# A change to a kernel

A Trainium2 kernel in raw Bass. Each change is traced through the code before it is run; then its result is given, and at the end why.

## The inputs

From the reference program:

~~~python
D_MODEL = 1024
BATCH = 1
SEQ = 512
DEPTH = 2
HEAD_DIM = 64
D_MIX = D_MODEL
D_FF = 2816
PLE_DIM = 256
ROPE_THETA = 10000.0
LN_EPS = 1e-5
RMS_EPS = 1e-6
NEG_INF = -1e30
LOG_FLOOR = 1e-30
ATTN_QBLK = 128
NSA_WIDTH = D_MIX // 4
NSA_HEADS = NSA_WIDTH // HEAD_DIM
NSA_KV = 1
CMP_LEN = 32
CMP_STRIDE = 16
CMP_HID = 256
SEL_BLOCK = 64
SEL_TOPN = 16
SEL_FORCE = 1e4
NSA_WINDOW = 512
NSA_QBLK = SEL_BLOCK
SWA_WIDTH = D_MIX // 4
SWA_HEADS = SWA_WIDTH // HEAD_DIM
SWA_KV = 2
SWA_WINDOW = 128
HGRN_WIDTH = D_MIX // 2
HGRN_HEADS = 4
HGRN_DIM = HGRN_WIDTH // HGRN_HEADS
HGRN_CHUNK = 64
N_IN = (NSA_WIDTH + 6 * NSA_KV * HEAD_DIM + 3 * NSA_HEADS
        + SWA_WIDTH + 2 * SWA_KV * HEAD_DIM + 4 * HGRN_WIDTH)
kernel_name = 'hybrid_nsa_swa_hgrn2_macaron_deepnorm'
_drawn_inputs = setup_inputs
def setup_inputs(seed: int = 0) -> dict:
    key = jax.random.key(seed)
    ks = jax.random.split(key, 20)
    f32 = jnp.float32
    beta = (8.0 * DEPTH) ** -0.25
    def nrm(k, shape, scale):
        return jax.random.normal(k, shape, f32) * scale
    return {
        'x': nrm(ks[0], (BATCH, SEQ, D_MODEL), 1.0),
        'p': nrm(ks[1], (DEPTH, BATCH, SEQ, PLE_DIM), 1.0),
        'ln_g': 1.0 + nrm(ks[2], (DEPTH, 3, D_MODEL), 0.02),
        'ln_b': nrm(ks[3], (DEPTH, 3, D_MODEL), 0.02),
        'ffn_w_gu': nrm(ks[4], (DEPTH, 2, D_MODEL, 2 * D_FF), D_MODEL ** -0.5),
        'ffn_w_down': nrm(ks[5], (DEPTH, 2, D_FF, D_MODEL), beta * D_FF ** -0.5),
        'w_in': nrm(ks[6], (DEPTH, D_MODEL, N_IN), D_MODEL ** -0.5),
        'w_out': nrm(ks[7], (DEPTH, D_MIX, D_MODEL), beta * D_MIX ** -0.5),
        'cmp_pos': nrm(ks[8], (DEPTH, CMP_LEN, HEAD_DIM), 0.1),
        'cmp_k_w1': nrm(ks[9], (DEPTH, CMP_LEN * HEAD_DIM, CMP_HID), (CMP_LEN * HEAD_DIM) ** -0.5),
        'cmp_k_w2': nrm(ks[10], (DEPTH, CMP_HID, HEAD_DIM), CMP_HID ** -0.5),
        'cmp_v_w1': nrm(ks[11], (DEPTH, CMP_LEN * HEAD_DIM, CMP_HID), (CMP_LEN * HEAD_DIM) ** -0.5),
        'cmp_v_w2': nrm(ks[12], (DEPTH, CMP_HID, HEAD_DIM), CMP_HID ** -0.5),
        'swa_sinks': nrm(ks[13], (DEPTH, SWA_HEADS), 0.5),
        'hgrn_lb_raw': nrm(ks[14], (DEPTH, HGRN_WIDTH), 0.1),
        'hgrn_norm_g': 1.0 + nrm(ks[15], (DEPTH, HGRN_WIDTH), 0.02),
        'ple_w': nrm(ks[16], (DEPTH, PLE_DIM, D_MODEL), beta * PLE_DIM ** -0.5),
        'ple_gate_w': nrm(ks[17], (DEPTH, D_MODEL, D_MODEL), D_MODEL ** -0.5),
        'ple_gate_b': nrm(ks[18], (DEPTH, D_MODEL), 0.02),
    }
def setup_inputs(seed=0):
    import zlib
    import numpy as np
    out = dict(_drawn_inputs(seed))
    spreads = {}
    factors = {'cmp_pos': 7.947,
     'cmp_k_w1': 4.628,
     'cmp_k_w2': 4.836,
     'swa_sinks': 8.0,
     'hgrn_lb_raw': 4.548,
     'hgrn_norm_g': 8.0,
     'ple_gate_b': 8.0}
    for name, (base, spread) in spreads.items():
        noise = np.random.default_rng([zlib.crc32(name.encode()), seed]).standard_normal(out[name].shape)
        drawn = base * np.exp(spread * noise) if base else spread * noise
        out[name] = __import__('jax').numpy.asarray(drawn.astype(out[name].dtype))
    for name, factor in factors.items():
        out[name] = (out[name] * factor).astype(out[name].dtype)
    return out
~~~

## The kernel

This version passes the check below. Parts that the changes do not touch are left out, as marked.

~~~python
from contextlib import ExitStack
import numpy as np
import concourse.bass as bass
from concourse import mybir
F32 = mybir.dt.float32
F32R = mybir.dt.float32r
BF16 = mybir.dt.bfloat16
ALU = mybir.AluOpType
ACT = mybir.ActivationFunctionType
AX = mybir.AxisListType
P = 128
D_MODEL, SEQ, DEPTH, D_FF, PLE_DIM = 1024, 512, 2, 2816, 256
HEAD_DIM, NSA_HEADS, SWA_HEADS, HGRN_HEADS = 64, 4, 4, 4
# ... lines 14 to 17 left out
QT = SEQ // P
# ... lines 19 to 24 left out
SCALE = HEAD_DIM ** -0.5
# ... lines 26 to 29 left out
LEVELS, FINE = 7, 4
T_Q, T_CMP, T_KK, T_VV, T_GATE, T_SQ, T_SK, T_SV, T_HQ, T_HF, T_HI, T_HG = 0, 2, 3, 4, 5, 6, 8, 9, 10, 14, 18, 22
C_ID, C_BAND, C_CAUSAL, C_CMP = (P * k for k in range(4))
# ... lines 33 to 40 left out
def shape_constants():
# ... lines 42 to 45 left out
    c[:, C_CAUSAL:C_CAUSAL + P] = np.where(k <= q, 0.0, MASKED)
# ... lines 47 to 63 left out
def build(nc, x, p, ln_g, ln_b, ffn_w_gu, ffn_w_down, w_in, w_out, cmp_pos, cmp_k_w1, cmp_k_w2, cmp_v_w1,
          cmp_v_w2, swa_sinks, hgrn_lb_raw, hgrn_norm_g, ple_w, ple_gate_w, ple_gate_b, consts_d, rope_d, out):
    with ExitStack() as whole:
# ... lines 67 to 72 left out
        ps = whole.enter_context(nc.psum_tensor("banks", [P, 8, 512], F32))
# ... lines 74 to 77 left out
        ident_b = place(low, "ident_b", [P, 2 * P], BF16)
# ... lines 79 to 94 left out
        SIZE = {"y_raw": (2, 4, 2), "y_ok": (DT - 1, DT - 2, DT - 1), "m0_mm": 1, "squared": (DT - 1, DT - 2, DT - 1), "sq_used": (DT - 1, 0, DT - 1), "pair_sum": 1, "acc": (DT - 4, DT - 5, DT - 4),
# ... lines 96 to 108 left out
                "half_done": DT, "s_ready": 24, "nb_ready": 24, "exp_done": 24, "p_norm": 24, "pt_ready": 24,
# ... lines 110 to 115 left out
        def upto(name, i, n):
            size = SIZE[name]
            if isinstance(size, int):
                return sems[name], size * i + n
            return sems[name], (i // len(size)) * sum(size) + sum(size[:i % len(size)]) + n
# ... lines 121 to 125 left out
        def piece_of(w, layer, k0, kt, c0, n=P):
            return w[layer].rearrange("(t p) n -> p t n", p=P)[:, k0:k0 + kt, c0:c0 + n]
# ... lines 128 to 132 left out
        DOWN = ((0, 8), (8, 8), (16, 6))
        CMP_PIECES = 8
        for layer in range(DEPTH):
            for half in range(2):
# ... lines 137 to 140 left out
                for j in range(DT):
                    for k0, kt in DOWN:
                        add(piece_of(ffn_w_down[layer], half, k0, kt, j * P), kt)
# ... lines 144 to 197 left out
        def split_hi(act, n):
            if n >= TOTAL:
                return
            c = split_at[n]
            act.wait_ge(raw_in[c % RAW], arrived(c))
            if n >= SPLIT:
                act.wait_ge(sems["mm_done"], n - SPLIT + 1)
            act.activation(part_view(whi, n), raw_view(c).rearrange("p k n -> p (k n)"), ACT.Copy).then_inc(sems["hi_done"], 1)
        def split_lo(dve, n):
            if n >= TOTAL:
                return
            dve.wait_ge(sems["hi_done"], n + 1)
            dve.tensor_tensor(part_view(wlo, n), raw_view(split_at[n]).rearrange("p k n -> p (k n)"), part_view(whi, n),
                              ALU.subtract).then_inc(sems["lo_done"], 1)
# ... lines 212 to 217 left out
        def multiply(pe, n, bank, hi, lo, first=True, last=True, ks=None, ready=None, finish=True):
            kt = stream[split_at[n]][1]
            ks = range(kt) if ks is None else ks
            pe.wait_ge(sems["lo_done"], n + 1)
            slot = n % SPLIT
            for i, k in enumerate(ks):
                if ready:
                    ready(k)
                mm = three(pe, ps[:, bank, :], whi[:, slot, k, :], wlo[:, slot, k, :], hi(k), lo(k),
                           first and i == 0, last and i == len(ks) - 1)
# ... lines 228 to 246 left out
        HALVES = (slice(0, SEQ // 2), slice(SEQ // 2, SEQ))
        def multiply_halves(pe, n, banks, i, behind=None):
# ... lines 249 to 287 left out
        def root_act(act, i, h):
# ... lines 289 to 291 left out
            act.activation(shift[:, cols], shift[:, cols], ACT.Exp, scale=-0.5).then_inc(sems["r_out"], 1)
        def tile_act(act, i, h, j):
# ... lines 294 to 298 left out
            act.activation(xhi[:, j, cols], xT[:, j, cols], ACT.Identity, bias=b, scale=g).then_inc(sems[x_hi], 1)
            act.activation(xT[:, j, cols], xT[:, j, cols], ACT.Identity, bias=b, scale=g).then_inc(sems[affine], 1)
# ... lines 301 to 315 left out
            dve.tensor_tensor(xT[:, j, cols], xT[:, j, cols], ps[:, (6, 7)[h], cols], ALU.subtract).then_inc(sems["dve_step"], 1)
# ... lines 317 to 320 left out
            dve.wait_ge(sems["dve_step"], centred)
# ... lines 322 to 374 left out
        def ffn_pe(pe, layer, half):
# ... lines 376 to 383 left out
            def last_tile(part, bank, cols, ks):
                k0 = DOWN[part][0]
                slot = (last + part) % SPLIT
                for k in ks:
                    mm = three(pe, ps[:, bank, cols], whi[:, slot, k, :], wlo[:, slot, k, :], hhi[:, k0 + k, cols], hlo[:, k0 + k, cols],
                               k0 + k == 0, k0 + k == FT - 1)
# ... lines 390 to 395 left out
            for j in range(DT - 1):
                for part, (k0, kt) in enumerate(DOWN):
                    if part == 0 and j >= 2:
                        pe.wait_ge(*(upto("y_raw", i, j - 1) if j < 4 else upto("y_ok", i, j - 1)))
                    if j == 0 and part < 2:
                        pe.wait_ge(*upto("h_lo", f, k0 + kt))
                    def ready(k):
                        pe.wait_ge(*upto("h_lo", f, k0 + k + 1))
                    multiply(pe, n0 + UP + 3 * j + part, 4 + j % 2, lambda k: hhi[:, k0 + k, :], lambda k: hlo[:, k0 + k, :],
# ... lines 405 to 446 left out
        def ffn_act(act, layer, half):
# ... lines 448 to 456 left out
            for s in range(3, UP + 3 * DT):
# ... lines 458 to 461 left out
                for n in ahead(s) if s < UP + 3 * DT - 2 else ():
                    split_hi(act, n0 + n)
# ... lines 464 to 490 left out
            split_hi(act, following + 1)
            tile_act(act, i, 0, 0)
            split_hi(act, following + 2)
            tile_act(act, i, 0, 1)
            tile_act(act, i, 0, 2)
            if half:
                split_hi(act, following + 3)
# ... lines 498 to 502 left out
            for j in range(DT):
                tile_act(act, i, 1, j)
                if j == 4:
                    split_hi(act, following + 3 + half)
            if half:
                act.preload_act_table_set("silu_and_others")
        def ffn_dve(dve, layer, half):
# ... lines 510 to 526 left out
            for s in range(3, UP + 3 * DT):
# ... lines 528 to 535 left out
                for n in ahead(s) if s < UP + 3 * DT - 2 else ():
                    split_lo(dve, n0 + n)
# ... lines 538 to 566 left out
            split_lo(dve, following + 1)
# ... lines 568 to 572 left out
            split_lo(dve, following + 2)
            low_dve(dve, i, 0, 1)
            evict_half(1)
            tiles_dve(dve, i, a, 2 if half else 3, 4.0 * LN_EPS, lambda: split_lo(dve, following + 3) if half else None,
                      lambda: split_lo(dve, following + 3 + half))
# ... lines 578 to 600 left out
        def embed_pe(pe, layer, at_, tiles):
# ... lines 602 to 606 left out
            for j in tiles:
# ... lines 608 to 611 left out
                m = whole_.index(j)
# ... lines 613 to 670 left out
        def ple_act(act, layer):
            n0 = first_of["ple", layer]
            piece = (1, 2, 3, 5, 6, 7, 9, 10)
            def sigm(j):
# ... lines 675 to 677 left out
                act.activation(gate[:, j % 2, :], ps[:, G_BANK[j], :], ACT.Tanh, scale=0.5,
# ... lines 679 to 683 left out
            for j in range(3):
                sigm(j)
                split_hi(act, n0 + 5 + j)
            split_hi(act, n0 + 8)
            for j in range(3, 6):
                sigm(j)
                split_hi(act, n0 + 6 + j)
            split_hi(act, n0 + 12)
            sigm(6)
            split_hi(act, n0 + 13)
            if layer < DEPTH - 1:
# ... lines 695 to 699 left out
                split_hi(act, n0 + 14)
            else:
                for j in range(4):
                    out_tile(act, j)
                for h, cols in enumerate(HALVES):
# ... lines 705 to 709 left out
                    act.activation(gate[:, 1, cols], ps[:, LAST_BANK[h], cols], ACT.Tanh, scale=0.5,
# ... lines 711 to 715 left out
        def ple_dve(dve, layer):
# ... lines 717 to 726 left out
            for j in range(3):
                combine(j)
                split_lo(dve, n0 + 5 + j)
            split_lo(dve, n0 + 8)
            for j in range(3, 6):
                combine(j)
                split_lo(dve, n0 + 6 + j)
            split_lo(dve, n0 + 12)
            combine(6)
            split_lo(dve, n0 + 13)
            if layer < DEPTH - 1:
# ... lines 738 to 742 left out
                split_lo(dve, n0 + 14)
# ... lines 744 to 756 left out
        proj = place(at_m, "proj", [P, 22, SEQ])
# ... lines 758 to 789 left out
        prob = [lev[:, 4:6, :], lev[:, 6:8, :], lev[:, 2:4, :]]
# ... lines 791 to 797 left out
        H, STEPS, FIRST_STEP, N_IN = HGRN_HEADS, HGRN_HEADS * QT, 7, 26
# ... lines 799 to 804 left out
        def projected(eng, layer, tile):
            eng.wait_ge(*chunk_out(layer, ORDER.index(tile)))
# ... lines 807 to 813 left out
        def chunk_tile(s):
            return gate_of(ORDER[s] - T_HG) if ORDER[s] >= T_HG else proj[:, ORDER[s], :]
# ... lines 816 to 831 left out
        def tokens(c):
            return slice(c * P, (c + 1) * P)
        def fours(b):
            return slice(32 * b, 32 * b + 32)
        def half(hh):
            return slice(64 * hh, 64 * hh + 64)
# ... lines 838 to 845 left out
        def blocks_of(kv):
            return proj[:, BLK[kv], :].rearrange("p (l n) -> p l n", n=32)
        def w_cmp(c):
            return raw[:, c % RAW, :, :].rearrange("p k n -> p (k n)").rearrange("p (a m) -> p a m", m=CMP_HID)
        def in_pe(pe, layer):
            i, n0 = mix_of(layer)
            def values_turned(h):
# ... lines 853 to 855 left out
                for c in range(QT):
                    mm = pe.transpose(ps[:, 4, tokens(c)], proj[:, T_HI + h, tokens(c)], ident[:])
                mm.then_inc(sems["b4_mm"], 1)
            def products(n):
# ... lines 860 to 875 left out
                keys, queries = proj[:, T_HF + h, tok], proj[:, T_HQ + h, tok]
# ... lines 877 to 882 left out
                elif h + 1 < H:
                    values_turned(h + 1)
                else:
                    pe.wait_ge(*upto("b4_out", layer, 4 * H))
                    projected(pe, layer, T_VV)
                    for c in range(QT):
                        mm = pe.transpose(ps[:, 4, tokens(c)], proj[:, T_VV, tokens(c)], ident[:])
# ... lines 890 to 911 left out
            def behind(h, k):
                if (h, k) == (0, 0):
                    second_mean(pe, 3 * layer)
                    second_squares(pe, 3 * layer, 3)
            multiply_halves(pe, n0, (0, 1, 2), 3 * layer, behind)
            for s in range(3, N_IN):
                if s == N_IN - 2:
                    pe.wait_ge(*upto("blk_done", layer, 2))
                    for e in range(3):
                        eighth(pe, layer, e)
                if s == N_IN - 1:
# ... lines 923 to 928 stand in the diff
                if s > 3:
                    pe.wait_ge(*chunk_out(layer, 2 if s == 4 else s - 2))
                multiply(pe, n0 + s, chunk_bank(s), lambda k: xhi[:, k, :], lambda k: xlo[:, k, :])
                n = s - FIRST_STEP
                if s == 4:
                    pe.wait_ge(*upto("misc_in", layer, 16 * 3))
                    pe.transpose(ps[:, 7, 0:CMP_LEN], pos2, ident[0:CMP_LEN, 0:CMP_LEN]).then_inc(sems["pos_turned"], 1)
                if n == -1:
                    values_turned(0)
                if 1 <= n <= STEPS:
                    outputs(n - 1)
                for h in range(H - 1):
# ... lines 941 to 944 left out
                if s == LATE + 1:
                    pe.wait_ge(*upto("o_raw", layer, H))
                    projected(pe, layer, T_SV)
                    for c in range(QT):
                        mm = pe.transpose(ps[:, 6, tokens(c)], proj[:, T_SV, tokens(c)], ident[:])
                    mm.then_inc(sems["sv_turned"], 1)
        def in_act(act, layer):
# ... lines 952 to 958 left out
            def part(h, k):
                if k == 0:
# ... lines 961 to 963 left out
                    then(act, "act", act.activation(lsp[:], proj[:, T_HF + h, :], ACT.Abs))
                    then(act, "act", act.activation(lsp[:], lsp[:], ACT.Exp, scale=-1.0))
                    act.activation(lsp[:], lsp[:], ACT.Ln, bias=1.0).then_inc(sems["a0"], 1)
                if k == 1:
                    act.wait_ge(*upto("d0", layer, h + 1))
                    act.activation(proj[:, T_HF + h, :], karg[:], ACT.Exp, scale=-1.0, bias=hgp[:, layer, 1, h:h + 1])
                    then(act, "act", act.activation(lsg[:], lsg[:], ACT.Abs))
                    then(act, "act", act.activation(lsg[:], lsg[:], ACT.Exp, scale=-1.0))
                    act.activation(lsg[:], lsg[:], ACT.Ln, bias=1.0).then_inc(sems["a1"], 1)
                if k == 2:
                    act.wait_ge(*upto("d2", layer, h + 1))
                    act.wait_ge(*upto("p2", layer, h + 1))
                    for l0, l1 in ((0, 4), (4, LEVELS)):
                        l2 = lev[:, LEVELS * (h % 2) + l0:LEVELS * (h % 2) + l1, :].rearrange("p l n -> p (l n)")
                        act.activation(l2, l2, ACT.Exp).then_inc(sems["lev_exp"], 1)
                    act.activation(kd_of(h), kd_of(h), ACT.Exp)
                    act.activation(dec[:, h % 2, :], cum[:, :].rearrange("p (c n) -> p c n", n=P)[:, :, P - 1], ACT.Exp)
                    act.activation(qd_of(h), cum[:], ACT.Exp).then_inc(sems["a2"], 1)
# ... lines 982 to 994 left out
            def other_half(r):
                projected(act, layer, ROPE[r][0])
                if r == 0:
                    act.wait_ge(*upto("lev_exp", layer, 2 * H))
                if r >= 2:
                    act.wait_ge(*upto("rope_out", layer, r - 1))
                for b in range(4):
                    to, of = slice(32 * b, 32 * b + 32), slice(32 * (b ^ 1), 32 * (b ^ 1) + 32)
                    act.activation(rope_t[r % 2][to, :], proj[of, ROPE[r][0], :], ACT.Copy).then_inc(sems["rope_swap"], 1)
            out(0)
            out(2)
            for s in range(3, N_IN + 1):
# ... lines 1007 to 1011 left out
                for m in ahead(s):
                    if m < N_IN and not split_before(n - 1):
                        split_hi(act, n0 + m)
                if 0 <= n < STEPS and c == 2:
                    keys_out(n)
                if split_before(n):
                    split_hi(act, n0 + s + 4)
                if -4 <= n < STEPS and c < 3 and h + 1 < H and n != -2:
# ... lines 1020 to 1028 left out
                for g in range(H):
                    if n == squares_step(g):
# ... lines 1031 to 1033 left out
                        act.activation(rms[:], proj[:, T_HI + g, :], ACT.Square).then_inc(sems["sq_done"], 1)
                    if n == squares_step(g) + 1 and g < 3:
                        root(act, layer, g)
                if s == LATE + 2:
                    act.wait_ge(*upto("sv_turned", layer, 1))
                    act.activation(v_tok[:, 1].rearrange("p c d -> p (c d)"), ps[:, 6, :], ACT.Copy).then_inc(sems["sv_out"], 1)
                if s in ROPE_STEPS:
                    other_half(ROPE_STEPS.index(s))
                for r, src, dst in ((2, T_SK, T_SK_SWAP), (5, T_KK, T_KK_SWAP)):
                    if s == ROPE_STEPS[r] + (1 if r == 5 else 3):
                        act.wait_ge(*upto("rope_out", layer, r + 1))
                        for hh in range(2):
                            act.activation(proj[half(1 - hh), dst, :], proj[half(hh), src, :], ACT.Copy).then_inc(sems["swapped"], 1)
                if s == N_IN - 1:
# ... lines 1048 to 1053 stand in the diff
            act.activation(rms[:], rms[:], ACT.Exp, scale=-0.5).then_inc(sems["rs_act"], 1)
        def in_dve(dve, layer):
            i, n0 = mix_of(layer)
            def out(s):
                dve.wait_ge(sems["mm_done"], n0 + s + 1)
                dve.tensor_copy(chunk_tile(s), ps[:, chunk_bank(s), :]).then_inc(sems["out_dve"], 1)
            def part(h, k):
                z = proj[:, T_HF + h, :]
                log_lb, one_m, lb = (hgp[:, layer, q, h:h + 1] for q in range(3))
                if k == 0:
                    dve.wait_ge(*upto("a0", layer, h + 1))
                    if h:
# ... lines 1066 to 1089 left out
                if k == 3:
                    projected(dve, layer, T_HQ + h)
                    for lv in range(LEVELS):
# ... lines 1093 to 1095 left out
                        dve.tensor_tensor(r, r, pairs(proj[:, T_HQ + h, :], lv, 1), ALU.mult)
                    dve.wait_ge(*upto("a2", layer, h + 1))
                    dve.tensor_tensor(qd_of(h), qd_of(h), proj[:, T_HQ + h, :], ALU.mult).then_inc(sems["d3"], 1)
# ... lines 1099 to 1109 left out
            def choose(n):
# ... lines 1111 to 1113 left out
                for lv in range(FINE + 1, -1, -1):
                    chosen = hmask[:, tokens(lv)].bitcast(mybir.dt.int32)
                    one, all_ = ps[:, 3, tokens(3 if lv > FINE else 0)], att[:, n % 2, :]
                    if lv < FINE:
                        chosen, all_ = (pairs(v, lv, 1) for v in (chosen, all_))
                        one = ps[:, 2, P * lv:P * lv + 64].rearrange("p (a m) -> p a m", m=1 << lv)
                    d = dve.copy_predicated(all_, chosen, one)
# ... lines 1121 to 1123 left out
            def rotate(r):
                src, dst = (proj[:, t, :] for t in ROPE[r])
# ... lines 1126 to 1132 left out
            def cut_blocks(kv):
# ... lines 1134 to 1137 left out
                full = proj[half(kv), T_CMP, :]
                for s_ in range(2):
                    for up in range(2):
                        src = full[:, 16 * up:16 * up + 16 * N_CMP].rearrange("p (n l s) -> p s l n", l=8, s=2)[:, s_]
                        pos = pos_t[half(kv), 16 * up:16 * up + 16].rearrange("p (l s) -> p s l", s=2)[:, s_]
                        d = dve.tensor_tensor(blocks_of(kv)[half(s_), 8 * up:8 * up + 8, 0:N_CMP], src,
                                              pos[:, :, None].broadcast_to([64, 8, N_CMP]), ALU.add)
                d.then_inc(sems["blk_done"], 1)
            out(1)
            for s in range(3, N_IN + 1):
                n, h, c = s - FIRST_STEP, (s - FIRST_STEP) // QT, (s - FIRST_STEP) % QT
                if by_dve(s - 1) and s > 3:
                    out(s - 1)
                if s - 1 in ROPE_STEPS:
# ... lines 1152 to 1157 stand in the diff
                if -4 <= n < STEPS and h + 1 < H:
                    part(h + 1, c)
                if 1 <= n <= STEPS and (n - 1) % QT < QT - 1:
                    keep_state(n - 1)
                if n == 0:
                    dve.wait_ge(*upto("misc_in", layer, 16 * 3))
                    dve.wait_ge(*upto("made", layer, 3))
                if 0 <= n < STEPS:
                    choose(n)
                for g in range(H):
                    if n == QT * g + QT:
                        dve.wait_ge(*upto("pv_done", layer, n))
                        dve.tensor_copy(proj[:, T_HI + g, :], ps[:, 6, :]).then_inc(sems["o_raw"], 1)
                    if n == squares_step(g) + 1:
                        dve.wait_ge(*upto("ms_mm", layer, g + 1))
                        dve.tensor_scalar(var[:], ps[:, 7, :], float(D_MODEL // P), RMS_EPS, ALU.mult, ALU.add).then_inc(sems["ms_out"], 1)
                    if n == squares_step(g) + 2 and g < 3:
                        scaled_head(dve, layer, g)
                if s == 5:
                    dve.wait_ge(*upto("pos_turned", layer, 1))
                    dve.tensor_copy(pos_t[:], ps[:, 7, 0:CMP_LEN]).then_inc(sems["pos_out"], 1)
                if s in (LATE - 2, LATE - 1):
                    cut_blocks(s - LATE + 2)
                if s == LATE + 1:
                    gated(dve, layer, 0)
                    gated(dve, layer, 1)
# ... lines 1184 to 1189 stand in the diff
            then(dve, "dve", dve.tensor_tensor(var[:], var[:], rms[:], ALU.mult))
            then(dve, "dve", dve.scalar_tensor_tensor(out=var[:], in0=var[:], scalar=-0.5, in1=rms[:], op0=ALU.mult, op1=ALU.mult))
            then(dve, "dve", dve.scalar_tensor_tensor(out=var[:], in0=var[:], scalar=1.5, in1=rms[:], op0=ALU.add, op1=ALU.mult))
            dve.scalar_tensor_tensor(out=o, in0=var[:], scalar=par[:, PNG + H * layer + g:PNG + H * layer + g + 1], in1=o,
                                     op0=ALU.mult, op1=ALU.mult).then_inc(sems["o_done"], 1)
        def open_gates(dve, layer):
            dve.wait_ge(*upto("gates_in", layer, 1))
            then(dve, "dve", dve.tensor_scalar(gates[:], gates[:], 0.5, 0.5, ALU.mult, ALU.add))
            then(dve, "dve", dve.tensor_scalar(anyv[:], c_mat(C_CMP, 1), -1.0, None, ALU.is_ge))
            g0 = gates[:, 0, :].rearrange("p (h b) -> p b h", b=3)[:, 0]
            then(dve, "dve", dve.tensor_scalar(g0, g0, anyv[:, 0:1], None, ALU.mult))
        def gated(dve, layer, h):
            dve.wait_ge(*chunk_out(layer, ORDER.index(T_HG + h)))
            dve.wait_ge(*upto("o_done", layer, h + 1))
            dve.tensor_tensor(proj[:, T_HI + h, :], proj[:, T_HI + h, :], gate_of(h), ALU.mult).then_inc(sems["hg_gated"], 1)
        def in_pool(pool, layer):
# ... lines 1206 to 1211 left out
            for h in range(H):
# ... lines 1213 to 1224 left out
        def mix_sp(sp, state, layer):
# ... lines 1226 to 1229 left out
            for hh in range(2):
                sp.dma_start(pos2[:, half(hh)], cmp_pos[layer]).then_inc(sems["misc_in"], 16)
            load_until(sp, state, split_at[n0 + 12])
            for hh in range(2):
                sp.dma_start(w2k[:, :, half(hh)], cmp_k_w2[layer].rearrange("(t p) n -> p t n", p=P)).then_inc(sems["aux_in"], 16)
            sp.dma_start(w2v[:], cmp_v_w2[layer].rearrange("(t p) n -> p t n", p=P)).then_inc(sems["aux_in"], 16)
            load_until(sp, state, split_at[n0 + 22])
            sp.wait_ge(*upto("d1", layer, H))
            sp.wait_ge(*upto("a1", layer, H))
            sp.dma_start(cos[:], rope_d[:, 0:SEQ]).then_inc(sems["rope_in"], 16)
            sp.dma_start(sin[:], rope_d[:, SEQ:2 * SEQ]).then_inc(sems["rope_in"], 16)
            load_until(sp, state, split_at[n0 + N_IN + DT + KH - 1] + 1)
        SWA, SLC, WIN = range(3)
        SWA_N, GROUPS = 2 * QT, 4
        units = [(SWA, g, i, max(i - 1, 0)) for g in range(2) for i in range(QT)]
        units += [(kind, g, i, 0) for g in range(2) for i in range(QT) for kind in (SLC, WIN)]
        UNITS = len(units)
        ENDS = (QT - 1, 2 * QT - 1, 4 * QT - 1, 6 * QT - 1)
        GROUP_TILE = (2, 3, 0, 1)
        KH = DT // 2
        ATT_BANK = (2, 3, 0, 1, 4, 5, 2, 3)
# ... lines 1251 to 1261 stand in the diff
        def c_mat(c, n=P):
            return mask_b[:, c - C_MASK:c - C_MASK + n]
        def turned_both(n):
            return ps[:, 4, :].rearrange("p (h n) -> p h n", h=2)[:, :, 0:width(n)]
        def value_of(kind, g, c):
            if kind == SWA:
                return v_tok[:, 1, c, 64 * g:64 * g + 64]
            u = kind - SLC
# ... lines 1270 to 1287 stand in the diff
                if kind == SWA:
# ... lines 1289 to 1304 stand in the diff
                then(dve, "dve", dve.scalar_tensor_tensor(out=m2, in0=m2, scalar=SCALE, in1=two_sinks, op0=ALU.mult, op1=ALU.max))
                dve.tensor_tensor(es, two_sinks, m2, ALU.subtract)
                dve.tensor_scalar(nb2, m2, -1.0, None, ALU.mult).then_inc(sems["nb_ready"], 1)
            else:
                dve.tensor_scalar(nb2, m2, -SCALE, None, ALU.mult).then_inc(sems["nb_ready"], 1)
        def exponentials(act, layer, n):
            kind, w_ = units[n][0], width(n)
            act.wait_ge(*upto("nb_ready", layer, n + 1))
            if n == 1:
                act.wait_ge(*upto("c_mm", layer, STEPS))
            if n == 2:
                act.wait_ge(*upto("hg_gated", layer, H))
# ... lines 1317 to 1323 stand in the diff
            one = cmp_at[layer, e]
            pe.wait_ge(raw_in[one % RAW], arrived(one))
            for k in range(2):
                for kv in range(2):
                    mm = pe.matmul(ps[fours(2 * k + kv), 5, 0:CMP_HID], blocks_of(kv)[:, 2 * e + k, :], w_cmp(one)[:, 2 * kv + k, :],
                                   start=(e == 0), stop=(e == CMP_PIECES - 1))
            mm.then_inc(sems["cmp_mm"], 1)
        def heads_pe(pe, layer):
            i_norm, n0 = mix_of(layer)
            w0 = n0 + N_IN
            def evicted(n):
                pe.wait_ge(*upto("ev_act", layer, n + 1))
            def turn(n):
# ... lines 1337 to 1343 left out
                for hh in range(2):
                    b, c0 = (4, 2 * P * hh) if units[n][0] == SWA else (4 + hh, 0)
                    for c in range(width(n) // P):
                        mm = pe.transpose(ps[:, b, c0 + c * P:c0 + (c + 1) * P], prob[n % 3][:, hh, tokens(c)], ident[:])
                mm.then_inc(sems["pt_ready"], 1)
            def values(n):
                kind, g, i, k0 = units[n]
# ... lines 1351 to 1353 left out
                elif n - 1 in ENDS:
                    pe.wait_ge(*upto("o_lo", layer, ENDS.index(n - 1) + 1))
                blocks = width(n) // P
                for c in range(blocks):
                    for hh in range(2):
                        mm = pe.matmul(ps[half(hh), 6, tokens(i)], value_of(kind, g, k0 + c), prob_t[:, n % 3, hh, tokens(c)],
                                       start=(c == 0 and (kind == SWA or (kind == SLC and i == 0))),
                                       stop=(kind == SWA and c == blocks - 1))
                if n in ENDS[2:]:
                    pe.wait_ge(*upto("pct_out", layer, 1))
                    for i4 in range(QT):
                        for hh in range(2):
                            mm = pe.matmul(ps[half(hh), 6, tokens(i4)], vc[:, (2 * i4 + hh) % 4, :], pt_cmp[:, tokens(2 * g + i4 // 2)],
                                           start=False, stop=(i4 == QT - 1))
                mm.then_inc(sems["v_done"], 1)
            def compressed(n):
                for e in CMP_TURNS.get(n, ()):
                    eighth(pe, layer, e)
                if n == GATE_TURN:
                    pe.wait_ge(*upto("b4_out", layer, 4 * H + 1))
                    projected(pe, layer, T_GATE)
                    for c in range(QT):
                        mm = pe.transpose(ps[:, 4, 32 * c:32 * c + 32], proj[0:32, T_GATE, tokens(c)], ident[0:32, 0:32])
# ... lines 1377 to 1392 left out
                if n == SC_TURN:
                    pe.wait_ge(*upto("kc_out", layer, 6))
                    masks = c_mat(C_CMP, QT * NC).rearrange("p (i z n) -> p i z n", z=1, n=NC).broadcast_to([P, QT, 2, NC])
                    for g in range(2):
                        pe.matmul(ps[:, 7, g * 2 * QT * NC:(g + 1) * 2 * QT * NC], ident_b[:, 0:P], masks, start=True, stop=False)
                        for i in range(QT):
                            o = ps[:, 7, (g * QT + i) * 2 * NC:(g * QT + i + 1) * 2 * NC]
                            mm = pe.matmul(o, proj[:, T_Q + g, tokens(i)], kc[:, :, :].rearrange("p s n -> p (s n)"), start=False, stop=(i == QT - 1))
# ... lines 1401 to 1407 left out
            def chunk(n):
                c = CHUNK_TURNS.index(n)
                if c == 0:
                    pe.wait_ge(*upto("ms_out", layer, H))
                elif n == SC_TURN + 1:
                    pe.wait_ge(*upto("sc_sub", layer, 1))
                elif n == PCT_TURN + 1:
                    pe.wait_ge(*upto("pct_out", layer, 1))
                else:
                    pe.wait_ge(*upto("half_done", layer, c))
                def head_there(k):
                    pe.wait_ge(*upto("hg_lo", layer, k + 1))
                multiply(pe, w0 + c, 7, lambda k: xhi[:, KH + k, :], lambda k: xlo[:, KH + k, :], ready=None if c else head_there)
            def att_piece(a, ks, bank, first=True, last=True):
                n, k0 = w0 + DT + a % KH, KH * (a // KH)
                slot = n % SPLIT
                pe.wait_ge(sems["lo_done"], n + 1)
                for i, k in enumerate(ks):
                    mm = three(pe, ps[:, bank, :], whi[:, slot, k0 + k, :], wlo[:, slot, k0 + k, :], xhi[:, k, :], xlo[:, k, :],
                               first and i == 0, last and i == len(ks) - 1)
                if last:
                    mm.then_inc(sems["mm_done" if k0 else "att_mm"], 1)
            def att_half(a, h, bank):
                n = w0 + DT + a - KH
# ... lines 1432 to 1437 left out
            def squared(h, j):
                if j < DT - 2:
                    pe.wait_ge(*upto("squared", i_norm, j + 1))
                else:
                    pe.wait_ge(*upto("sq_half", i_norm, 2 * h + j - (DT - 2) + 1))
                return pe.matmul(ps[:, (7, 4)[h], HALVES[h]], mean_w[:], sq_m[j][:, HALVES[h]], start=(j == 0), stop=(j == DT - 1))
            def means(h):
                to, cols = ps[:, (6, 7)[h], HALVES[h]], HALVES[h]
                pe.wait_ge(*upto("acc", i_norm, DT - 5))
                pe.matmul(to, mean_w[:], xsum[:, cols], start=True, stop=False)
                for j in (DT - 2, DT - 1):
# ... lines 1449 to 1463 stand in the diff
                if n >= UNITS:
                    a = n - UNITS
                    pe.wait_ge(*upto("exp_done", layer, UNITS if a >= 2 else UNITS - 1))
                    pe.wait_ge(*upto("o_lo", layer, GROUPS - 1))
                    att_piece(a, (2, 3, 0), ATT_BANK[a], last=False)
            pe.wait_ge(*upto("o_lo", layer, GROUPS))
            for a in range(4):
                att_piece(a, (1,), ATT_BANK[a], first=False)
            m0_pe(pe, i_norm)
            att_piece(4, range(KH), ATT_BANK[4])
            att_piece(5, range(KH), ATT_BANK[5])
# ... lines 1475 to 1492 left out
        def heads_act(act, layer):
            i_norm, n0 = mix_of(layer)
            w0 = n0 + N_IN
# ... lines 1496 to 1498 left out
            def between(n):
                for g in HG_HI.get(n, ()):
                    act.wait_ge(sems["mm_done"], w0)
                    act.wait_ge(*upto("hg_gated", layer, g + 1))
                    act.activation(xhi[:, 4 + g, :], proj[:, T_HI + g, :], ACT.Copy).then_inc(sems["hg_hi"], 1)
# ... lines 1504 to 1507 left out
                if n == HID_ACT - 1:
                    act.preload_act_table_set("exp_and_others")
                    act.wait_ge(*upto("gates_raw", layer, 1))
                    act.activation(gates[:], gates[:], ACT.Tanh, scale=0.5).then_inc(sems["gates_in"], 1)
# ... lines 1512 to 1514 left out
                if n == HID_ACT:
                    act.wait_ge(*upto("hid_sum", layer, 1))
                    act.activation(hid_t, hid_odd, ACT.Tanh, scale=0.5).then_inc(sems["hid_act"], 1)
# ... lines 1518 to 1522 left out
                if n == KC_TURN:
                    act.wait_ge(*upto("kc_mm", layer, 1))
                    act.wait_ge(*upto("made", layer, 4))
                    act.wait_ge(*upto("vc_zero", layer, 1))
                    for s_ in range(2):
                        act.activation(kc[half(s_), s_, 0:N_CMP], ps[half(s_), 7, 0:N_CMP], ACT.Copy, scale=0.5).then_inc(sems["kc_out"], 1)
                    for q4 in range(4):
                        rows_ = slice(32 * q4, 32 * q4 + 32)
                        act.activation(vc[rows_, q4, :], ps[rows_, 7, P:P + HEAD_DIM], ACT.Copy, scale=0.5).then_inc(sems["kc_out"], 1)
                if n == SC_TURN + 1:
                    act.wait_ge(*upto("sc_sub", layer, 1))
                    act.activation(p_cmp, p_cmp, ACT.Exp, scale=SCALE).then_inc(sems["sc_exp"], 1)
                if n == PCT_TURN:
# ... lines 1536 to 1542 stand in the diff
                    act.wait_ge(*upto("pt_ready", layer, m + 1))
                    if m >= 3:
                        act.wait_ge(*upto("v_done", layer, m - 2))
                    src = turned_both(m) if units[m][0] == SWA else ps[:, 4:6, 0:width(m)]
# ... lines 1547 to 1553 stand in the diff
            def square(j):
                act.wait_ge(*upto("y_ok", i_norm, j + 1))
                act.activation(sq_m[j], xT[:, j, :], ACT.Square).then_inc(sems["squared"], 1)
            def square_half(j, h):
                act.wait_ge(*upto("y_half", i_norm, 2 * h + j - (DT - 2) + 1))
                act.activation(sq_m[j][:, HALVES[h]], xT[:, j, HALVES[h]], ACT.Square).then_inc(sems["sq_half"], 1)
            for j in range(4):
                square(j)
            square(4)
            split_hi(act, w0 + DT + KH)
            square(5)
            square_half(6, 0)
            square_half(7, 0)
            split_hi(act, w0 + DT + KH + 1)
            split_hi(act, w0 + DT + KH + 2)
# ... lines 1569 to 1573 left out
                tile_act(act, i_norm, 0, j)
            stats_act(act, i_norm, 1)
            root_act(act, i_norm, 1)
            for j in range(3, DT):
                tile_act(act, i_norm, 0, j)
            for j in range(DT):
                tile_act(act, i_norm, 1, j)
                if j == 4:
                    split_hi(act, w0 + DT + KH + 3)
            act.preload_act_table_set("silu_and_others")
        def heads_dve(dve, layer):
# ... lines 1585 to 1592 stand in the diff
                    dve.wait_ge(*upto("hid_odd", layer, 1))
                    dve.tensor_tensor(hid_odd, hid_odd, ps[half(0), 5, 0:CMP_HID], ALU.add).then_inc(sems["hid_sum"], 1)
                if n == HID_DVE:
                    dve.wait_ge(*upto("hid_act", layer, 1))
                    dve.wait_ge(*upto("hid_sum", layer, 1))
                    dve.scalar_tensor_tensor(out=hid_t, in0=hid_t, scalar=1.0, in1=hid_odd,
                                             op0=ALU.add, op1=ALU.mult).then_inc(sems["hid_dve"], 1)
                if n == SC_TURN:
                    dve.wait_ge(*upto("sc_ready", layer, 1))
                    sc = ps[:, 7, :].rearrange("p (u n) -> p u n", n=NC)
                    then(dve, "dve", dve.tensor_reduce(st_cmp[:, 0, :], sc, AX.X, ALU.max))
# ... lines 1604 to 1613 left out
            def half_out(c):
                dve.wait_ge(sems["mm_done"], w0 + c + 1)
                dve.scalar_tensor_tensor(out=xT[:, c, :], in0=xT[:, c, :], scalar=ALPHA, in1=ps[:, 7, :],
                                         op0=ALU.mult, op1=ALU.add).then_inc(sems["half_done"], 1)
            def normalise(n):
                kind, g, i, k0 = units[n]
                w_, s2, r2 = width(n), sums[:, n % 2, :], rec[:, n % 2, :]
                dve.wait_ge(*upto("exp_done", layer, n + 1))
                if kind == SWA:
                    then(dve, "dve", dve.tensor_tensor(s2, s2, e_sink[:, n % 2, :], ALU.add))
                then(dve, "dve", dve.reciprocal(r2, s2))
                if kind != SWA:
                    gk = gates[:, i, :].rearrange("p (h b) -> p b h", b=3)[:, kind, 2 * g:2 * g + 2]
                    then(dve, "dve", dve.tensor_tensor(r2, r2, gk, ALU.mult))
                for hh in range(2):
                    p_ = prob[n % 3][:, hh, 0:w_]
                    d = dve.tensor_scalar(p_, p_, rec[:, n % 2, hh:hh + 1], None, ALU.mult)
                d.then_inc(sems["p_norm"], 1)
            def out_lo(g):
                dve.wait_ge(*upto("o_hi", layer, g + 1))
# ... lines 1634 to 1640 stand in the diff
                    dve.tensor_tensor(xlo[:, 4 + g, :], proj[:, T_HI + g, :], xhi[:, 4 + g, :], ALU.subtract).then_inc(sems["hg_lo"], 1)
# ... lines 1642 to 1649 stand in the diff
                between(n)
            def add(a, bank, sem):
                if a < KH:
                    dve.wait_ge(*upto("att_mm", layer, a + 1))
                else:
                    dve.wait_ge(sems["mm_done"], w0 + DT + a - KH + 1)
                dve.tensor_tensor(xT[:, a, :], xT[:, a, :], ps[:, bank, :], ALU.add).then_inc(sems[sem], 1)
            def less(a, sem):
                return dve.tensor_tensor(xT[:, a, :], xT[:, a, :], shift[:], ALU.subtract).then_inc(sems[sem], 1)
            def pre(a):
                less(a, "dve_step")
# ... lines 1661 to 1671 left out
                dve.wait_ge(sems["dve_step"], ready)
# ... lines 1673 to 1675 left out
            def add_half(a, h, bank):
                if h:
                    dve.wait_ge(sems["mm_done"], w0 + DT + a - KH + 1)
# ... lines 1679 to 1682 left out
            dve.wait_ge(sems["dve_step"], last)
            add_half(6, 0, 2)
            add_half(7, 0, 3)
            split_lo(dve, w0 + DT + KH)
            split_lo(dve, w0 + DT + KH + 1)
            add_half(6, 1, 0)
            split_lo(dve, w0 + DT + KH + 2)
# ... lines 1690 to 1700 left out
            tiles_dve(dve, i_norm, a, 4, LN_EPS, lambda: None, lambda: split_lo(dve, w0 + DT + KH + 3))
# ... lines 1702 to 1746 left out
        def first_products(pe, u, ks):
            pe.wait_ge(sems["lo_done"], u + 1)
            for k in ks:
# ... lines 1750 to 1771 left out
        def start_act(act):
# ... lines 1773 to 1781 left out
            split_hi(act, 0)
# ... lines 1783 to 1785 left out
            split_hi(act, 1)
            whole_tile(0)
            whole_tile(1)
            split_hi(act, 2)
# ... lines 1790 to 1793 left out
            split_hi(act, 3)
# ... lines 1795 to 1797 left out
            act.activation(lbs[:, 3, :], lbs[:, 1, :], ACT.Exp)
            act.activation(lbs[:, 4, :], lbs[:, 2, :], ACT.Exp).then_inc(sems["lba"], 1)
# ... lines 1800 to 1803 left out
            act.activation(ident_b[:, 0:P], ident[:], ACT.Copy)
            act.preload_act_table_set("silu_and_others")
        def start_dve(dve):
# ... lines 1807 to 1810 left out
            split_lo(dve, 0)
# ... lines 1812 to 1814 left out
            split_lo(dve, 1)
            split_lo(dve, 2)
            for j in range(4, DT):
                low_part(j)
            split_lo(dve, 3)
# ... lines 1820 to 1920 left out
~~~

## The check

Each version is built for the chip and then run in the instruction-level simulator with its race detector on. The run must end, and the outputs must be finite and agree with the reference within bounds. A version can fail by a data race, a semaphore race, a deadlock, NaN or inf, wrong values, a read of memory that it has not written, or a refusal by the build. The simulator fills memory that was never written with NaN and refuses most reads of bytes that still belong to an earlier tile.

## Change 1, to the kernel above

~~~diff
--- before.py
+++ after.py
@@ -923,6 +923,7 @@
                     pe.wait_ge(*upto("rope_out", layer, 3))
                     pe.wait_ge(*upto("swapped", layer, 2))
                     scores(pe, layer, 0)
+                    scores(pe, layer, 1)
                     for e in range(3, 6):
                         eighth(pe, layer, e)
                     square_mean(H - 1)
@@ -1048,6 +1049,8 @@
                     act.preload_act_table_set("natural_log_exp_and_others")
                     root(act, layer, H - 1)
                     exponentials(act, layer, 0)
+                    exponentials(act, layer, 1)
+                    split_hi(act, n0 + N_IN)
         def root(act, layer, g):
             act.wait_ge(*upto("ms_out", layer, g + 1))
             then(act, "act", act.activation(rms[:], var[:], ACT.Ln))
@@ -1152,6 +1155,7 @@
                     rotate(ROPE_STEPS.index(s - 1))
                 if s == N_IN - 1:
                     row_max(dve, layer, 0)
+                    row_max(dve, layer, 1)
                 for m in ahead(s):
                     if m < N_IN:
                         split_lo(dve, n0 + m)
@@ -1184,6 +1188,8 @@
                 if s == LATE + 2:
                     gated(dve, layer, 2)
             scaled_head(dve, layer, H - 1)
+            gated(dve, layer, H - 1)
+            split_lo(dve, n0 + N_IN)
         def scaled_head(dve, layer, g):
             o = proj[:, T_HI + g, :]
             dve.wait_ge(*upto("rs_act", layer, g + 1))
@@ -1251,11 +1257,10 @@
         CMP_TURNS = {-1: (6, 7)}
         GATE_TURN = 1
         HID_ODD, HID_SUM, HID_ACT, HID_DVE, HID_TURN, KC_TURN, SC_TURN, PCT_TURN = 4, 5, 6, 7, 9, 10, 11, 14
-        GATED = {0: (3,)}
         HG_HI = {0: (0, 1), 1: (2, 3)}
         HG_LO = {1: (0, 1), 2: (2, 3)}
         CHUNK_TURNS = (2, 4, 6, 7, 12, 15, 18, 21)
-        SPLIT_TURNS = (0, 2, 4, 5, 10, 13, 16, 19, 21, 22, 23, 24)
+        SPLIT_TURNS = (2, 4, 5, 10, 13, 16, 19, 21, 22, 23, 24)
         def width(n):
             kind, g, i, k0 = units[n]
             return (i + 1 - k0) * P
@@ -1270,18 +1275,18 @@
             return v_tok[:, 0, c, 64 * u:64 * u + 64]
         def score_bank(n):
             return 2 if n == 0 else 2 * (n % 2)
+        def score_cols(n):
+            return slice(P, P + width(n)) if n == 1 else slice(0, width(n))
         def scores(pe, layer, n):
             kind, g, i, k0 = units[n]
-            if n == 1:
-                pe.wait_ge(*upto("exp_done", layer, 1))
-            if n >= 3:
+            if n >= 2:
                 pe.wait_ge(*upto("exp_done", layer, n - 1))
             if n == 2:
                 pe.wait_ge(*chunk_out(layer, N_IN - 1))
                 pe.wait_ge(*chunk_out(layer, N_IN - 2))
             if n == SWA_N:
                 pe.wait_ge(*upto("swapped", layer, 4))
-            w_ = width(n)
+            w_, c0 = width(n), score_cols(n).start
             wm = w_ if kind == SWA else P
             for hh in range(2):
                 qs = proj[half(hh), T_SQ + g if kind == SWA else (T_HQ + 1, T_HF + 1)[g], tokens(i)]
@@ -1289,16 +1294,16 @@
                     ks = T_SK if g == hh else T_SK_SWAP
                 else:
                     ks = T_KK if kind - SLC == hh else T_KK_SWAP
-                pe.matmul(ps[:, score_bank(n) + hh, 0:w_], qs, proj[half(hh), ks, k0 * P:(i + 1) * P], start=True, stop=False)
+                pe.matmul(ps[:, score_bank(n) + hh, c0:c0 + w_], qs, proj[half(hh), ks, k0 * P:(i + 1) * P], start=True, stop=False)
             for hh in range(2):
-                mm = pe.matmul(ps[:, score_bank(n) + hh, w_ - wm:w_], ident_b[:, 0:P], c_mat(C_CAUSAL + P - wm, wm), start=False, stop=True)
+                mm = pe.matmul(ps[:, score_bank(n) + hh, c0 + w_ - wm:c0 + w_], ident_b[:, 0:P], c_mat(C_CAUSAL + P - wm, wm), start=False, stop=True)
             mm.then_inc(sems["s_ready"], 1)
         def row_max(dve, layer, n):
             kind, g, i, k0 = units[n]
             w_ = width(n)
             m2, nb2, es = mx[:, n % 2, :], nb[:, n % 2, :], e_sink[:, n % 2, :]
-            all_ = ps[:, score_bank(n):score_bank(n) + 2, 0:w_]
-            dve.wait_ge(*upto("s_ready", layer, n + 1))
+            all_ = ps[:, score_bank(n):score_bank(n) + 2, score_cols(n)]
+            dve.wait_ge(*upto("s_ready", layer, max(n + 1, 2)))
             then(dve, "dve", dve.tensor_reduce(m2, all_, AX.X, ALU.max))
             if kind == SWA:
                 two_sinks = sinks[:, SWA_HEADS * layer + 2 * g:SWA_HEADS * layer + 2 * g + 2]
@@ -1317,7 +1322,7 @@
             if kind == SWA:
                 act.activation(e_sink[:, n % 2, :], e_sink[:, n % 2, :], ACT.Exp)
             for hh in range(2):
-                e = act.activation(prob[n % 3][:, hh, 0:w_], ps[:, score_bank(n) + hh, 0:w_], ACT.Exp, scale=SCALE,
+                e = act.activation(prob[n % 3][:, hh, 0:w_], ps[:, score_bank(n) + hh, score_cols(n)], ACT.Exp, scale=SCALE,
                                    bias=nb[:, n % 2, hh:hh + 1], accum_out=sums[:, n % 2, hh:hh + 1])
             e.then_inc(sems["exp_done"], 1)
         def eighth(pe, layer, e):
@@ -1449,15 +1454,16 @@
                     pe.wait_ge(*upto("y_half", i_norm, 2 * h + j - (DT - 2) + 1))
                     mm = pe.matmul(to, mean_w[:], xT[:, j, cols], start=False, stop=(j == DT - 1))
                 mm.then_inc(sems["mean_mm"], 1)
-            scores(pe, layer, 1)
             compressed(-1)
             for n in range(UNITS + 4):
                 if n >= 4:
                     values(n - 4)
+                if n == CHUNK_TURNS[0]:
+                    chunk(n)
                 if 0 < n < UNITS - 1:
                     scores(pe, layer, n + 1)
                 compressed(n)
-                if n in CHUNK_TURNS:
+                if n in CHUNK_TURNS[1:]:
                     chunk(n)
                 if 2 <= n < UNITS + 2:
                     turn(n - 2)
@@ -1536,7 +1542,7 @@
                     act.wait_ge(*upto("pct_ready", layer, 1))
                     act.activation(pt_cmp, ps[:, 7, :], ACT.Copy).then_inc(sems["pct_out"], 1)
                 if n in SPLIT_TURNS:
-                    split_hi(act, w0 + SPLIT_TURNS.index(n))
+                    split_hi(act, w0 + 1 + SPLIT_TURNS.index(n))
             for n in range(UNITS + 4):
                 if 3 <= n < UNITS + 3:
                     m = n - 3
@@ -1547,7 +1553,7 @@
                     act.activation(prob_t[:, m % 3, :, 0:width(m)], src, ACT.Copy).then_inc(sems["ev_act"], 1)
                 if n - 4 in ENDS:
                     out_hi(ENDS.index(n - 4))
-                if 0 < n < UNITS:
+                if 1 < n < UNITS:
                     exponentials(act, layer, n)
                 between(n)
             act.preload_act_table_set("natural_log_exp_and_others")
@@ -1585,8 +1591,6 @@
             i_norm, n0 = mix_of(layer)
             w0 = n0 + N_IN
             def between(n):
-                for g in GATED.get(n, ()):
-                    gated(dve, layer, g)
                 if n == HID_ACT:
                     open_gates(dve, layer)
                 if n == HID_SUM:
@@ -1634,7 +1638,9 @@
                 j = GROUP_TILE[g]
                 dve.tensor_tensor(xlo[:, j, :], ps[:, 6, :], xhi[:, j, :], ALU.subtract).then_inc(sems["o_lo"], 1)
             for n in range(UNITS + 4):
-                if 0 < n < UNITS:
+                if n == 1:
+                    normalise(0)
+                if 1 < n < UNITS:
                     row_max(dve, layer, n)
                 for g in HG_LO.get(n, ()):
                     dve.wait_ge(*upto("hg_hi", layer, g + 1))
@@ -1642,8 +1648,8 @@
                 if n - 1 in CHUNK_TURNS:
                     half_out(CHUNK_TURNS.index(n - 1))
                 if n - 1 in SPLIT_TURNS:
-                    split_lo(dve, w0 + SPLIT_TURNS.index(n - 1))
-                if 1 <= n <= UNITS:
+                    split_lo(dve, w0 + 1 + SPLIT_TURNS.index(n - 1))
+                if 2 <= n <= UNITS:
                     normalise(n - 1)
                 if n - 4 in ENDS:
                     out_lo(ENDS.index(n - 4))
~~~

### Trace

1. The hunks in order.
 - in_pe, s == 25: `scores(pe, layer, 1)` added (banks 2 and 3, `s_ready`).
 - in_act, s == 25: `exponentials(act, layer, 1)` (prob[1] = lev[:, 6:8], `sums[:, 1]`, `exp_done`) and `split_hi(act, n0 + N_IN)` (whi, `hi_done`).
 - in_dve, s == 25: `row_max(dve, layer, 1)`. At its end: `gated(dve, layer, H - 1)` and `split_lo(dve, n0 + N_IN)`.
 - Tables: GATED removed, the leading 0 of SPLIT_TURNS removed.
 - `score_cols`, and the waits and columns of `scores`, `row_max` and `exponentials`.
 - heads_pe: `scores(pe, layer, 1)` removed, chunk(2) placed before scores(3).
 - heads_act and heads_dve: split offsets shifted by one, unit 1 skipped, `normalise(0)` moved.

2. Columns. units[0] = (SWA, 0, 0, 0) has width 128, and units[1] = (SWA, 0, 1, 0) has width 256. Unit 0 takes columns 0:128 and unit 1 takes 128:384, both in banks 2 and 3, inside 512. For unit 1, wm = 256, so the mask matmul covers 128:384 and reads C_CAUSAL - 128 = C_BAND, 256 columns. Operand shapes agree.

3. Does unit 1's `start=True` hurt unit 0? The Trainium skill's PSUM page says that it clears bits over the whole bank and not the data. Unit 0's mask matmuls, `start=False, stop=True`, come earlier on the same in-order engine. Nothing accumulates into unit 0 afterwards, so its data stand. Unit 1's mask finds its own bits set and adds.

4. Are unit 1's operands there? It reads T_SQ tokens 128:256, T_SK for hh = 0 and T_SK_SWAP for hh = 1. PE has just waited for `rope_out` 3 and `swapped` 2, which cover the rotated key and both copied halves. The last `choose`, n = 15, reads banks 2 and 3. `outputs(15)` runs at s = 23, but its waits are left out. Unit 0 already wrote both banks at this point.

5. PE write against DVE read in banks 2 and 3. `row_max(0)` and `row_max(1)` wait for `s_ready` max(n+1, 2) = 2, so both units are complete before DVE reads. `exponentials(0)` waits for nb_ready 1, which follows that. Closed.

6. ACT read against DVE read. After nb_ready 1, ACT runs `exponentials(0)` over banks 2 and 3, columns 0:128. Meanwhile DVE goes straight to `row_max(1)` over the same banks, columns 128:384. No wait orders these two. The PSUM page counts two engines reading one bank and quadrant at once as a collision on the chip. The bytes are disjoint and both are reads, so there is no race over contents, and step 5 keeps the writer away. Whether the check reports a read beside a read is not shown. This stays open as a risk.

7. Reuse of banks. `scores(2)` goes to banks 0 and 1, waiting for `exp_done` 1 and both chunk_out. `scores(3)` returns to banks 2 and 3, waiting for `exp_done` 2, so exponentials of 0 and 1 are both over. Exponential 1 itself waited for row_max(1) through nb_ready 2. For later n, `exp_done` n-1 frees unit n-2. Closed.

8. prob[1] is now written at s = 25. Formerly nb_ready 2 came after all of in_dve, including `gated(3)`. That implied order is gone. The explicit wait `c_mm` STEPS is kept and covers the products that read head 3's level 0 (slot 7). The gate tiles' place is left out; the separate `hg_gated` H wait sits on unit 2, whose prob is lev[:, 2:4], so gates there remain protected. No printed line puts a gate or a rope buffer in 6:8. `sums`, `nb`, `mx` and `e_sink` index 1 were last used by unit 23 of the former layer, whose `normalise` DVE has finished after `exp_done`.

9. Split numbering. Chunk w0 = n0 + 26 is split at ACT s = 25, after the loop over `ahead(s)`, which takes only m < 26. The eleven turns then give w0+1 to w0+11, the former numbers at the same turns: 2 gives w0+1, 24 gives w0+11. DVE follows in the same order, with w0 at the end of in_dve. `split_hi` waits for mm_done n-SPLIT+1; with SPLIT above 1 that needs only chunk 24 or earlier. SPLIT itself is left out. wlo is guarded through hi_done.

10. Can `split_hi(w0)` block for ever on raw arrival? A raw slot may have to be freed by `eighth` 3 to 7. PE runs 3 to 5 at s = 25 and 6 and 7 in `compressed(-1)`, now directly after in_pe. These wait only for raw arrival. The multiply between waits for chunk_out(23), which precedes the s = 25 block on whichever engine evicts it. Nothing printed on that path needs ACT beyond the new split.

11. Cycle at s = 25: row_max(0) needs both scores; scores need rope_out 3 and swapped 2, as before. ACT then needs nb_ready 1 and 2, which DVE gives without ACT in between. `root(H-1)` runs first on ACT and gives rs_act, which `scaled_head(H-1)` needs. `gated(3)` then waits for o_done 4, set by that call, and for its gate chunk. No cycle.

12. Chunk before scores(3), PE n = 2. `chunk(2)` waits for ms_out H, lo_done w0+1 and hg_lo 1 to 4. hg_lo 3 and 4 come at DVE n = 2, after `row_max(2)`, which needs scores(2) from PE n = 1. They also need hg_hi 3 and 4 from ACT between(1), reached without any exponential at ACT n = 1. So all four arrive before PE needs scores(3). DVE n = 3 waits on scores(3) first, then `half_out(0)`; PE issues both beforehand. No deadlock.

13. Coverage: `normalise(0)` runs at n = 1 and units 1 to 23 at n = 2 to 24; row_max and exponentials run 0 and 1 early, then 2 to 23. s_ready, nb_ready, exp_done and p_norm still count 24 in order. hg_gated still gets four increments.

14. Weighing: ordering, numbering and values hold on the printed lines. The riskiest new access is `row_max(1)` in banks 2 and 3: PE's writes are closed off by `max(n + 1, 2)`, while step 6 found no wait that orders ACT's read of other columns in those banks. If the check counts that, a bank conflict comes first. Otherwise a pass is expected, and that is the more probable outcome.

Verdict before the run: it passes the check (chance of passing: 66 in 100).

### Result

The version passed the check.

## Why change 1 passed

A near version failed with a data race:

~~~text
PsumBankConflict: PSUM bank conflict (core 0): DVE READ(banks) and the earlier PE WRITE(banks) both use PSUM bank 2, partitions 0-31, and nothing orders them: the earlier instruction is PE instruction #2913 and engine DVE is only synchronized with PE instructions through #2910.
Prior Instruction I-4499 :  PE Matmult out=[dt.float32@banks_set+1152:[[4096, 128], [1, 256]]] in=[dt.bfloat16@mask_b_51_set:[[768, 128], [1, 256]], dt.bfloat16@ident_b_52_set:[[256, 128], [1, 128]]] start_tensor_calc=False stop_tensor_calc=True tile_size=(128, 128) tile_position=(0, 0) 
[cut]
~~~

From that version to this one:

~~~diff
--- before.py
+++ after.py
@@ -1304,5 +1304,5 @@
             m2, nb2, es = mx[:, n % 2, :], nb[:, n % 2, :], e_sink[:, n % 2, :]
             all_ = ps[:, score_bank(n):score_bank(n) + 2, score_cols(n)]
-            dve.wait_ge(*upto("s_ready", layer, n + 1))
+            dve.wait_ge(*upto("s_ready", layer, max(n + 1, 2)))
             then(dve, "dve", dve.tensor_reduce(m2, all_, AX.X, ALU.max))
             if kind == SWA:
~~~

The weakest place is two units sharing banks 2 and 3. `scores(0)` fills columns 0:128, and right behind it on PE `scores(1)` fills 128:384. `row_max(0)` reads only 0:128, but the PSUM page's rule is by bank and quadrant, and the message applies it by bank and partitions: disjoint columns do not excuse a PE write beside a DVE read.

`max(n + 1, 2)` makes the first `row_max` wait for `s_ready` 2, so all of unit 1's writes are done before any `row_max` reads either bank.

The near version waited for `n + 1`, which is 1 for unit 0. Its message names a PE write at element 1152: bank 2 starts at 1024, so this is column 128, 256 wide, with `ident_b` and `mask_b`. That is unit 1's mask matmul for hh = 0. DVE was synchronized only through PE #2910 and the writer is #2913, the third matmul of `scores(1)` if #2910 is the last of `scores(0)`. The reader is not printed; it is likely the reduction in `row_max(0)`.

Later reuse of these banks by `scores` is held by `pe.wait_ge(*upto("exp_done", layer, n - 1))`.

The trace in hindsight. The forecast was right. Step 5 decided it.

Two wordings in step 8 are false. It says "all of in_dve, including `gated(3)`": before the change `gated(3)` stood in heads_dve through `GATED = {0: (3,)}`. It still came before `row_max(1)`, so the conclusion holds. Step 8 also names unit 23 as the last user of `e_sink` index 1; the printed code touches `e_sink` only where `kind == SWA`, so the last user is unit 7, and that conclusion holds too.

Step 6 says that no wait orders ACT's read and DVE's, but passes over `root(act, layer, H - 1)`, which precedes `exponentials(0)` and waits for `ms_out` H. If that increment follows `row_max(1)` on DVE, the reads are ordered; `squares_step` is left out. The pass settles only that the checker reported nothing, not the chip.

Steps 8 and 9 also rest on left-out buffer places and SPLIT.

When a second matmul group is put into other columns of a PSUM bank whose first group another engine is about to read, check that the first reader waits for the last write of both groups, or that PE waits for that reader before it writes the second group, because the conflict goes by bank and quadrant and not by column.
